# A change to a kernel

A Trainium2 kernel in raw Bass. Each change is traced through the code before it is run; then its result is given, and at the end why.

## The inputs

From the reference program:

~~~python
D_MODEL = 1024
BATCH = 1
SEQ = 256
DEPTH = 1
CHUNK = 64
GLA_HEADS = 4
GLA_DK = 64
GLA_DV = 128
GLA_GATE_RANK = 16
GLA_TAU = 16.0
ATT_HEADS = 8
ATT_DH = 64
IDX_HEADS = 8
IDX_DH = 32
TOPK_MAX = 256
Q_BLOCK = CHUNK
REL_BUCKETS = 32
REL_MAX_DIST = 128
N_GROUPS = 4
EXPERTS_PER_GROUP = 8
N_EXPERTS = N_GROUPS * EXPERTS_PER_GROUP
EXPERT_TOPK = 2
D_EXPERT = 128
EPS = 1e-6
GLA_QK_W = GLA_HEADS * GLA_DK
GLA_V_W = GLA_HEADS * GLA_DV
ATT_W = ATT_HEADS * ATT_DH
IDX_Q_W = IDX_HEADS * IDX_DH
SPLITS = (GLA_QK_W, GLA_QK_W, GLA_V_W, GLA_V_W, GLA_GATE_RANK, ATT_W, ATT_W, ATT_W, IDX_Q_W, IDX_DH, IDX_HEADS, D_MODEL, D_MODEL)
D_IN = 2 * GLA_QK_W + 2 * GLA_V_W + GLA_GATE_RANK + 3 * ATT_W + IDX_Q_W + IDX_DH + IDX_HEADS + 2 * D_MODEL
DEPTH_2 = 2
N_A_LAYERS = DEPTH_2 // 2
N_B_LAYERS = DEPTH_2 - N_A_LAYERS
D_FF = 2816
D_RNN = 1344
N_LRU_BLOCKS = 16
LRU_BLOCK = D_RNN // N_LRU_BLOCKS
CONV_WIDTH = 4
LRU_C = 8.0
N_HEADS = 16
HEAD_DIM = 64
Q_BLOCK_2 = 128
def setup_inputs(seed=0):
    out = dict(first_inputs(seed))
    for name, value in second_inputs(seed + 1).items():
        if name != "x":
            out[name + "_2"] = value
    return out
def setup_inputs(seed=0):
    import zlib
    import numpy as np
    out = dict(_drawn_inputs(seed))
    spreads = {}
    factors = {'g_gla': 4.161,
     'g_q': 8.0,
     'g_k': 8.0,
     'b_re': 8.0,
     'rg_b_a_2': 21.656,
     'rg_b_x_2': 8.0,
     'rel_bias': 3.267,
     'b_rg': 6.391,
     'ffn1_post_g_2': 2.727,
     'ffn2_post_g_2': 3.395,
     'kv_norm_g_2': 2.914}
    for name, (base, spread) in spreads.items():
        noise = np.random.default_rng([zlib.crc32(name.encode()), seed]).standard_normal(out[name].shape)
        drawn = base * np.exp(spread * noise) if base else spread * noise
        out[name] = jnp.asarray(drawn.astype(out[name].dtype))
    for name, factor in factors.items():
        out[name] = (out[name] * factor).astype(out[name].dtype)
    return out
~~~

## The kernel

This version passes the check below. Parts that the changes do not touch are left out, as marked.

~~~python
from contextlib import ExitStack
import numpy as np
import concourse.bass as bass
from concourse import mybir
F32 = mybir.dt.float32
F32R = mybir.dt.float32r
I32 = mybir.dt.int32
ALU = mybir.AluOpType
ACT = mybir.ActivationFunctionType
AX_X = mybir.AxisListType.X
P = 128
D = 1024
T = 256
NT = T // P
KT = D // P
CH = 64
EPS = 1e-6
RING = 6
PIECE = 1024
WID = 512
C_QA, C_KA, C_VA, C_RA, C_AL = 0, 256, 512, 1024, 1536
C_QB, C_KB, C_VB, C_QI, C_KI, C_WI, C_GA = 1552, 2064, 2576, 3088, 3344, 3376, 3384
MIXW = C_GA
D_IN = C_GA + 2 * D
E_N = 32
# ... lines 26 to 29 left out
RB, RN, RG = 112, 3, 4
# ... lines 31 to 44 left out
def shape_constants():
# ... lines 46 to 77 left out
    first = np.zeros((E_N, 256), np.float32)
# ... lines 79 to 86 left out
        self.fills, self.real, self.start = [0] * RING, [], {}
# ... lines 88 to 98 left out
PLAN = Plan()
# ... lines 100 to 116 left out
RG_CHUNKS = [(RNN * z + c * WID, min(WID, RNN - c * WID)) for z in (1, 0) for c in range(3)]
# ... lines 118 to 121 left out
def two_blocks(nc, A, consts, out):
    with ExitStack() as ctx:
# ... lines 124 to 129 left out
        def sem(name):
            return ctx.enter_context(nc.semaphore(name))
        ps = ctx.enter_context(nc.psum_tensor("ps", [P, 8, 512], F32))
        raw = sb("raw", [RING, PIECE])
        w_hi = sb("w_hi", [RING, PIECE], F32R)
        w_lo = sb("w_lo", [RING, PIECE], F32R)
        x_res = sb("x_res", [NT, D])
# ... lines 137 to 139 left out
        xT_hi, xT_lo = xT_both[:, 0], xT_both[:, 1]
        hid_hi = sb("hid_hi", [2, T], F32R)
        hid_lo = sb("hid_lo", [2, T], F32R)
# ... lines 143 to 151 left out
        const_in = sem("const_in")
        x_in = sem("x_in")
        small_in = sem("small_in")
        raw_in = [sem(f"raw_in{i}") for i in range(RING)]
        hi_done = sem("hi_done")
        lo_done = sem("lo_done")
        used = sem("used")
        evicted = sem("evicted")
        x_ready = sem("x_ready")
        x_part = sem("x_part")
        y_gained = sem("y_gained")
        norm_ssq = sem("norm_ssq")
        norm_sqrt = sem("norm_sqrt")
        norm_rstd = sem("norm_rstd")
        norm_diag = sem("norm_diag")
        norm_rb = sem("norm_rb")
        norm_tr = sem("norm_tr")
        gate_scaled = sem("gate_scaled")
        gate_sum = sem("gate_sum")
        up_sum = sem("up_sum")
        kq_evicted = sem("kq_evicted")
        norm_hi = sem("norm_hi")
        xT_ready = sem("xT_ready")
        silu_done = sem("silu_done")
        hid_mul = sem("hid_mul")
        hid_scl = sem("hid_scl")
        hid_cmb = sem("hid_cmb")
        hid_hi_ok = sem("hid_hi_ok")
        hid_ready = sem("hid_ready")
        y_ssq = sem("y_ssq")
# ... lines 182 to 187 stand in the diff
        act_chain = sem("act_chain")
        names = {}
        def sig(name):
            if name not in names:
                names[name] = sem(name)
            return names[name]
        def C(name, rows=P):
            lo, hi = CONST[name]
            return con[0:rows, lo:hi]
# ... lines 197 to 211 left out
        S_RSTD = sm(2)
        S_SQRT = sm(2)
        S_YSQRT = sm(2)
        S_WARM = sm(1)
        S_YSQ = sm(4)
        S_YB = sm(2)
# ... lines 218 to 227 left out
        RT = RN * RG
        S_CONVW, S_CONVB, S_LAM, S_BA, S_BX, S_SP = sm(4 * RT), sm(RT), sm(RT), sm(RT), sm(RT), sm(RT)
        def s_(at, n=1, parts=P):
            return small[0:parts, at:at + n]
# ... lines 232 to 237 left out
        M_BIAS = take(8 * T)
        bias = ar(M_BIAS, 8 * T).rearrange("p (h j) -> p h j", h=8)
# ... lines 240 to 287 left out
        m_hi = [(m01_hi, m01_hi, xT_hi, xT_hi)[g][0:RB, RN * (g % 2):RN * (g % 2) + RN, :] for g in range(RG)]
        m_lo = [(m01_lo, m01_lo, xT_lo, xT_lo)[g][0:RB, RN * (g % 2):RN * (g % 2) + RN, :] for g in range(RG)]
# ... lines 290 to 306 left out
        oT_hi = over("oT_hi", [KT, T], F32R, "xn", 0)
        oT_lo = over("oT_lo", [KT, T], F32R, "sq", 0)
        wf_hi = sb("wf_hi", [KT, 16], F32R)
        wf_lo = sb("wf_lo", [KT, 16], F32R)
        X_AT = {1: 2, 2: 4, 3: 6, 4: 8, 5: 10, 6: 10, 7: 12, 8: 14}
        X_FINAL = 2 * 7
        X_PART = {1: 1, 2: 3, 3: 5, 4: 6, 5: 7, 7: 8, 8: 9}
# ... lines 314 to 345 left out
        def _(sp):
# ... lines 347 to 433 left out
            for t in range(NT):
                for h in range(2):
                    r = slice(h * WID, (h + 1) * WID)
                    sp.wait_ge(x_ready, X_FINAL + 2 * t + h + 1)
                    sp.dma_start(out2[:, t, r], x_res[:, t, r]).then_inc(sig("out_done"), 16)
            sp.wait_ge(sig("out_done"), 64)
        @block.gpsimd
        def _(pool):
# ... lines 442 to 449 left out
            pool.wait_ge(used, 3)
# ... lines 451 to 481 left out
            for j in range(6):
                if j:
                    pool.wait_ge(post_used, j)
                pool.dma_start(g_post[:], posts[j % 3][j // 3:j // 3 + 1, :].broadcast_to([P, D])).then_inc(post_in, 16)
                if j == 3:
                    pool.wait_ge(sig("fc_ok"), 1)
                    pool.dma_start(fk[64:65, :, :], fn).then_inc(sig("fk_rows"), 16)
                    pool.dma_start(fk[65:66, :, :], C("rows", 16)).then_inc(sig("fk_rows"), 16)
                if j == 4:
                    pool.wait_ge(used, PLAN.start["q"])
                    pool.dma_start(fq[64:65, :, :], C("rows", 16)).then_inc(sig("fq_rows"), 16)
                    pool.dma_start(fq[65:66, :, :], fc).then_inc(sig("fq_rows"), 16)
                if j == 0:
                    pool.wait_ge(x_ready, 4)
# ... lines 496 to 506 left out
                if j == 1:
                    pool.wait_ge(x_ready, 8)
                    pool.dma_start(w_f, A["w_fgate_2"].rearrange("(p k) c -> p k c", p=P)).then_inc(sig("wf_in"), 16)
        @block.tensor
        def _(pe):
            def mm3(o, a_hi, a_lo, b_hi, b_lo, start, stop):
                pe.matmul(o, a_hi, b_hi, start=start, stop=False)
                pe.matmul(o, a_hi, b_lo, start=False, stop=False)
                return pe.matmul(o, a_lo, b_hi, start=False, stop=stop)
# ... lines 516 to 519 left out
                              stop=not add_zeros)
            WARM = {1: (2, 2, 8), 2: (0, 0, 0), 3: (2, 2, 0), 4: (2, 3, 2), 5: (2, 3, 2), 7: (2, 3, 2), 8: (2, 3, 2)}
# ... lines 522 to 529 stand in the diff
                for k in range(4):
                    m = pe.transpose(ps[:, 4 + 2 * t + g, k * P:(k + 1) * P], v[:, 4 * g + k, :], ident)
# ... lines 532 to 547 left out
            def token_major(i, bank, k0, kn, cw, first, last, kslot=None, xT=(xT_hi, xT_lo)):
                s = i % RING
                pe.wait_ge(lo_done, i + 1)
# ... lines 551 to 557 left out
                m.then_inc(used, PLAN.step(i))
# ... lines 559 to 563 left out
            def channel_major(s, o, step, xT=(xT_hi, xT_lo)):
# ... lines 565 to 567 left out
                m.then_inc(used, step)
            def channel_major_wide(s, bank, step, both):
# ... lines 570 to 577 left out
                m.then_inc(used, step)
            def first_pair(n, i, outs, steps):
# ... lines 580 to 582 left out
                for z in range(2):
                    pe.wait_ge(lo_done, i + z + 1)
# ... lines 585 to 594 left out
                for z, (hi, lo) in enumerate(views):
                    for k in range(KT):
                        m = pe.matmul(outs[z], hi[:, k, :], xT_lo[:, k, :], start=False, stop=k == KT - 1)
                    m.then_inc(used, steps[z])
            def feed_forward(ph, n, begin, between, after_second=None, both=xT_both, norm_n=None):
                b = PLAN.start[ph]
                c0 = HID0[ph]
                def up(f, i, par, between=None):
                    s = (b + 3 * par) % RING
                    pe.wait_ge(lo_done, i + 1)
# ... lines 605 to 607 left out
                    pe.wait_ge(lo_done, i + 2)
                    channel_major_wide((s + 1) % RING, 6 + par, 1, both)
                def up_narrow(i, par, step):
                    s = (b + 3 * par) % RING
                    xT = (both[:, 0], both[:, 1])
                    pe.wait_ge(lo_done, i + 1)
# ... lines 614 to 631 stand in the diff
                        down(c0 + f + 1, b + 9 + f, f % 2, f == 0, False, s=(b + 9 + f) % RING)
                else:
# ... lines 634 to 641 left out
                with pe.Fori(4 if ph == "moe" else 2, n - 2, 2) as f:
                    for par in range(2):
                        up(None, f * 3 + (b + 3 * par), par)
                        down(f + (c0 + par), f * 3 + (b + 3 * par + 2), 1 - par, False, False)
                f = n - 2
# ... lines 647 to 657 stand in the diff
                    c, k0 = 1 + (i - 3) // 4, 2 * ((i - 3) % 4)
                    if c >= 2 and k0 == 0:
                        pe.wait_ge(evicted, c - 1)
                    token_major(i, lambda t: ps[:, 2 * (c % 2) + t, :], k0, 2, WID, k0 == 0, k0 == 6)
# ... lines 662 to 669 left out
            def qk_transposes(z, bank):
                for a4 in range(4):
                    for t in range(NT):
                        c0 = (C_QB, C_KB)[z] + a4 * P
# ... lines 674 to 679 left out
            for t in range(NT):
                pe.wait_ge(xT_ready, 2 * t + 2)
                for i, (k0, kn) in enumerate(A_KS):
                    pe.wait_ge(lo_done, i + 1)
# ... lines 684 to 687 left out
                    if t:
                        m.then_inc(used, 1)
# ... lines 690 to 704 left out
            pe.matmul(ps[0:8, 5, 0:384], s_(S_REL, 8, 32), C("onehot", 32), start=True, stop=True).then_inc(sig("strip_ps"), 1)
# ... lines 706 to 841 left out
            def mix_transposes(h):
                pe.wait_ge(sig("mixed_ok"), h + 1)
                for t in range(NT):
                    for k in range(4):
# ... lines 846 to 864 stand in the diff
            for t in range(NT):
                out_half(0, t)
            mix_transposes(1)
            for k in (1, 2, 3):
                for t in range(NT):
                    out_half(k, t)
            pe.wait_ge(sig("mixT_ok"), 2)
            for t in range(NT):
# ... lines 873 to 883 stand in the diff
                b = PLAN.start["moe"]
                views = [(slot_view(w_hi, (b + z) % RING, KT, P), slot_view(w_lo, (b + z) % RING, KT, P)) for z in range(2)]
# ... lines 886 to 890 left out
                for z in range(2):
                    pe.wait_ge(lo_done, b + z + 1)
# ... lines 893 to 910 left out
                for z, (hi, lo) in enumerate(views):
                    for k in range(KT):
                        m = pe.matmul(ps[:, z, 0:T], hi[:, k, :], xT_lo[:, k, :], start=False, stop=k == KT - 1)
                    m.then_inc(used, (1, PLAN.step(b + 1))[z])
                def one_up(i, bank):
                    pe.wait_ge(lo_done, i + 1)
# ... lines 917 to 970 left out
            def rg_gates(g):
# ... lines 972 to 974 left out
                for z, w, ready in ((0, rg_wa, "r_ps"), (1, rg_wx, "i_ps")):
# ... lines 976 to 979 left out
                    for j in range(RN):
                        terms = ((0, 1), (1, 0, 2), (2, 1))[j]
                        for i in terms:
                            c1 = min(BAND[i][1], (j + 1) * RB)
                            at = BAND_AT[i] + j * RB - BAND[i][0]
# ... lines 985 to 1007 stand in the diff
                    cw = RG_CHUNKS[c][1]
                    if c >= 2 and k0 == 0:
                        pe.wait_ge(evicted, EV_RG + c - 1)
                    token_major(PLAN.start["rgin"] + q, lambda t: ps[:, 2 * (c % 2) + t, 0:cw], k0, kn, cw,
# ... lines 1012 to 1014 left out
            def rounded(t, g):
                pe.wait_ge(norm_hi, 4 * 3 + 2 * t + g + 1)
                for q in (2 * g, 2 * g + 1):
                    pe.wait_ge(lo_done, PLAN.start["rgin"] + q + 1)
# ... lines 1019 to 1030 left out
            for t in range(NT):
                pe.wait_ge(xT_ready, 4 * 3 + 2 * t + 2)
                for q in range(4):
# ... lines 1034 to 1036 left out
                    if t:
                        m.then_inc(used, 1)
# ... lines 1039 to 1056 left out
            rg_out(0)
            rg_gates(3)
            rg_out(1, (0,))
            gate_transposes(2)
# ... lines 1061 to 1068 stand in the diff
            spread(5, 7)
            for j in range(2, 8):
                pe.wait_ge(lo_done, b + j + 1)
# ... lines 1072 to 1089 left out
            def q_half(j, half):
                i = PLAN.start["q"] + j
                s = i % RING
                if half == 0:
                    pe.wait_ge(lo_done, i + 1)
# ... lines 1095 to 1100 left out
                if half:
                    m.then_inc(used, 1)
# ... lines 1103 to 1130 left out
            def fo_transposes(b, h):
                pe.wait_ge(sig("oa_ok"), 2 + b + 1)
                pe.wait_ge(sig("pT_ok"), 8 + h)
                for k in range(2):
                    for t in range(NT):
# ... lines 1136 to 1158 stand in the diff
                q_half(2, half)
            q_half(3, 0)
# ... lines 1161 to 1179 left out
            o_half(3, 1)
            fpv(15)
# ... lines 1182 to 1190 stand in the diff
            ch = [0]
            def link(ins):
                ch[0] += 1
                ins.then_inc(act_chain, 1)
                act.wait_ge(act_chain, ch[0])
            def hi(i, cols=PIECE, parts=P):
                if i >= len(PLAN.real) or not PLAN.real[i]:
                    return
                act.wait_ge(raw_in[i % RING], 16 * PLAN.real[i])
                if i >= RING:
                    act.wait_ge(used, i - RING + 1)
                act.activation(w_hi[0:parts, i % RING, 0:cols], raw[0:parts, i % RING, 0:cols], ACT.Copy)\
                    .then_inc(hi_done, PLAN.step(i))
            def gained(n, groups=range(4)):
                for j in groups:
                    t, g = j // 2, j % 2
                    act.wait_ge(norm_tr, 4 * n + j + 1)
                    for k in range(4):
                        m = act.activation(XT[n][0][:, 4 * g + k, t * P:(t + 1) * P], ps[:, 4 + j, k * P:(k + 1) * P], ACT.Copy,
# ... lines 1210 to 1215 stand in the diff
                act.activation(s_(S_SQRT + t), s_(S_SSQ + t), ACT.Sqrt, bias=C("eps"), scale=1.0 / D)\
                    .then_inc(norm_sqrt, 1)
# ... lines 1218 to 1247 left out
            def silu(count, par):
                act.wait_ge(gate_scaled, count)
                act.activation(sil[:, par, :], sil[:, par, :], ACT.Silu).then_inc(silu_done, 1)
            def hi_at(s, w_raw, w_used):
                act.wait_ge(raw_in[s], w_raw)
                act.wait_ge(used, w_used)
                act.activation(w_hi[:, s, :], raw[:, s, :], ACT.Copy).then_inc(hi_done, 1)
            def feed_forward(ph, n):
                b, c0 = PLAN.start[ph], HID0[ph]
# ... lines 1257 to 1278 left out
                silu(c0 + f + 1, f % 2)
                for i in range(b + 3 * n + 1, b + 3 * n + 1 + 3):
                    hi(i)
# ... lines 1282 to 1299 stand in the diff
                    hi(i, kn * cw)
                    i += 1
# ... lines 1302 to 1306 left out
            def evict(c, dst, f=ACT.Copy):
                act.wait_ge(used, 3 + 4 * c)
# ... lines 1309 to 1314 left out
            act.wait_ge(used, 3)
# ... lines 1316 to 1350 left out
            act.activation(ez, ez, ACT.Ln, bias=1.0).then_inc(sig("l_ok"), 1)
# ... lines 1352 to 1358 left out
            act.activation(s_(S_DEC, 8), ps[:, 7, 0:8], ACT.Exp, scale=1.0 / 16).then_inc(sig("ek_ok"), 1)
# ... lines 1360 to 1485 left out
            def rg_evict(c):
                act.wait_ge(used, PLAN.start["rgin"] + sum(len(k_groups(RG_CHUNKS[q][1])) for q in range(c + 1)))
                if c == 0:
                    act.wait_ge(norm_rstd, R_AT[3])
                c0, cw = RG_CHUNKS[c]
# ... lines 1491 to 1580 left out
            for h in range(2):
                act.wait_ge(used, b + 8 + 4 * (h + 1))
                for t in range(NT):
                    m = act.activation(fv[:, t, h * WID:(h + 1) * WID], ps[:, 2 * h + t, :], ACT.Copy,
                                       scale=s_(S_RSTD + t))
# ... lines 1586 to 1629 left out
        def _(dve):
            ch = [0]
            def link(ins):
                ch[0] += 1
                ins.then_inc(dve_chain, 1)
                dve.wait_ge(dve_chain, ch[0])
# ... lines 1636 to 1708 left out
            def weighted(f):
# ... lines 1710 to 1712 left out
                dve.tensor_copy(hid_hi[:, f, :], hid[:, f, :]).then_inc(hid_hi_ok, 1)
                dve.wait_ge(hid_hi_ok, f + 1)
                dve.tensor_tensor(hid_lo[:, f, :], hid[:, f, :], hid_hi[:, f, :].bitcast(F32), ALU.subtract)\
                    .then_inc(hid_ready, 1)
            def hidden(w_silu, w_used, par, e, cnt, cmb, bank, beside=None, both=None, free=None):
                dve.wait_ge(silu_done, w_silu)
                dve.tensor_tensor(sil[:, par, :], sil[:, par, :], rb[:], ALU.mult).then_inc(hid_scl, 1)
# ... lines 1720 to 1726 left out
                if both is None:
                    dve.wait_ge(used, w_used)
                    dve.tensor_tensor(hid[:, par, :], sil[:, par, :], ps[:, bank, 0:T], ALU.mult).then_inc(hid_mul, 1)
                else:
                    dve.wait_ge(used, w_used)
# ... lines 1732 to 1734 left out
                    dve.tensor_tensor(hid[:, par, :], sil[:, par, :], hid[:, par, :], ALU.mult).then_inc(hid_mul, 1)
                dve.wait_ge(hid_mul, cnt)
                if free is not None:
                    dve.wait_ge(used, free)
                dve.tensor_copy(hid_hi[:, par, :], hid[:, par, :]).then_inc(hid_hi_ok, 1)
                dve.wait_ge(hid_hi_ok, cnt)
                dve.tensor_tensor(hid_lo[:, par, :], hid[:, par, :], hid_hi[:, par, :].bitcast(F32), ALU.subtract)\
                    .then_inc(hid_ready, 1)
            def feed_forward(ph, n, norm_n, beside=None, low=False):
                b, c0, moe = PLAN.start[ph], HID0[ph], ph == "moe"
# ... lines 1745 to 1785 left out
                with dve.Fori(4 if moe else 2, n - 2, 2) as f:
                    i0 = dve.snap(f * 3 + b)
                    for par in range(2):
                        for j in range(3):
                            off = 3 * par + 3 + j
                            lo_at((b + off) % RING, i0 + (off + 1))
                            if j == 1:
                                scale_gate(i0 + (3 * par + 1), par, 4 + par, dve.snap(f + (w0 + par)))
                        c = dve.snap(f + (c0 + par + 1))
                        e = dve.snap(f + par) if moe else None
                        hidden(c, i0 + (3 * par + 2), par, e, c, c, 6 + par, None, dve.snap(f + (w0 + par)))
# ... lines 1797 to 1831 stand in the diff
                    link(dve.scalar_tensor_tensor(t1, t1, -0.5 * post, m, ALU.mult, ALU.mult))
                    dve.scalar_tensor_tensor(s_(S_YR + t), t1, 1.5 * post, y, ALU.add, ALU.mult).then_inc(y_rstd, 1)
                    dve.wait_ge(y_rstd, 2 * j + t + 1)
                    dve.wait_ge(y_gained, 4 * j + 2 * t + 2)
                    if j == 5:
                        for h in range(2):
                            r = slice(h * WID, (h + 1) * WID)
                            dve.scalar_tensor_tensor(x_res[:, t, r], xn[:, t, r], s_(S_YR + t), x_res[:, t, r], ALU.mult,
                                                     ALU.add).then_inc(x_ready, 1)
                    elif t == 0:
                        dve.scalar_tensor_tensor(x_res[:, t, :], xn[:, t, :], s_(S_YR + t), x_res[:, t, :], ALU.mult, ALU.add)\
                            .then_inc(x_ready, 1)
                    else:
                        xv = x_res[:, t, :].rearrange("p (c k) -> p c k", k=KT)
                        zv = xn[:, t, :].rearrange("p (c k) -> p c k", k=KT)
                        for g in range(2):
                            r = slice(4 * g, 4 * g + 4)
                            dve.scalar_tensor_tensor(xv[:, :, r], zv[:, :, r], s_(S_YR + t), xv[:, :, r], ALU.mult, ALU.add)\
                                .then_inc(x_ready if g else x_part, 1)
                dve.sem_inc(post_used, 1)
# ... lines 1852 to 1985 left out
            def logits(h):
# ... lines 1987 to 1997 left out
                for t in range(NT):
                    c = slice(0, P) if t == 0 else slice(P, 3 * P)
                    dve.tensor_tensor_reduce(prob[:, h % 4, c], prob[:, h % 4, c], notsel[:, t, 0:(t + 1) * P], -1.0, 3.0e38,
                                             ALU.add, ALU.min, s_(S_MIN + 2 * h + t)).then_inc(sig("nl_ok"), 1)
# ... lines 2002 to 2010 left out
            def oa_remainder(z):
                dve.wait_ge(sig("oaT_hi"), z + 1)
                r = slice(4 + 2 * z, 6 + 2 * z)
                dve.tensor_tensor(xT_lo[:, r, :].rearrange("p k t -> p (k t)"), ps[:, 5, :],
                                  xT_hi[:, r, :].rearrange("p k t -> p (k t)").bitcast(F32), ALU.subtract).then_inc(sig("oaT_ok"), 1)
# ... lines 2016 to 2029 left out
            for h in range(2):
                r = slice(h * WID, (h + 1) * WID)
                dve.wait_ge(evicted, 8 + h)
                dve.wait_ge(used, B + 2 * (h + 1))
# ... lines 2034 to 2037 left out
            def mix(h):
                r = slice(h * WID, (h + 1) * WID)
                dve.wait_ge(evicted, 10 + h)
                dve.wait_ge(used, B + 4 + 2 * (h + 1))
                link(dve.tensor_tensor(sq[:, :, r], ps[:, 6 - 2 * h:8 - 2 * h, :], gate[:, :, D + h * WID:D + (h + 1) * WID],
                                       ALU.mult))
                dve.tensor_tensor(xn[:, :, r], xn[:, :, r], sq[:, :, r], ALU.add).then_inc(sig("mixed_ok"), 1)
# ... lines 2045 to 2055 left out
            los(53, 54)
            mix_remainder(1)
# ... lines 2058 to 2064 stand in the diff
            dve.wait_ge(sig("logits_ps"), 1)
            for t in range(NT):
                m = dve.scalar_tensor_tensor(lg[:, t, :], ps[:, 3, 64 * t:64 * t + 36], s_(S_RSTD + t), s_(S_BR, 36),
                                             ALU.mult, ALU.add)
# ... lines 2069 to 2112 left out
            link(dve.tensor_tensor(o1, o1, o2, ALU.add))
            for t in range(NT):
                m = dve.tensor_tensor(rt[18 + t][:, 0:32].rearrange("p (g e) -> p g e", g=4),
                                      o1[:, t].unsqueeze(1).broadcast_to([P, 4, 8]),
                                      v2(4, 4)[:, t].unsqueeze(2).broadcast_to([P, 4, 8]), ALU.mult)
# ... lines 2118 to 2124 stand in the diff
                dve.wait_ge(sig("lam_exp"), 1)
                link(dve.tensor_scalar(s2, y, 2.0, None, ALU.add))
                link(dve.reciprocal(s2, s2))
                link(dve.tensor_tensor(s1, y, s2, ALU.mult))
                link(dve.tensor_tensor(s2, s1, s1, ALU.mult))
                link(dve.tensor_scalar(acc, s2, 2.0 / 17, 2.0 / 15, ALU.mult, ALU.add))
                for k in range(13, 0, -2):
                    link(dve.tensor_tensor(acc, acc, s2, ALU.mult))
                    link(dve.tensor_scalar(acc, acc, 2.0 / k, None, ALU.add))
                link(dve.tensor_tensor(acc, acc, s1, ALU.mult))
                link(dve.tensor_scalar(s1, s_(S_LAM, RT, RB), -1.0, 0.0, ALU.mult, ALU.max))
# ... lines 2136 to 2142 stand in the diff
                    if q < len(RG_PIECES):
                        c, _, kn = RG_PIECES[q]
                        lo(PLAN.start["rgin"] + q, kn * RG_CHUNKS[c][1])
                    else:
                        lo(PLAN.start["rgin"] + q, PIECE, RB)
# ... lines 2148 to 2173 left out
            def one_minus(g):
                dve.wait_ge(sig("exps_ok"), g + 1)
                dve.scalar_tensor_tensor(tv, qv, 1.0, tv, ALU.add, ALU.mult).then_inc(sig("om_ok"), 1)
# ... lines 2177 to 2189 left out
            def hidden_lo(g):
                dve.wait_ge(sig("rgm_hi"), g + 1)
                dve.tensor_tensor(m_lo[g], hv[g % 2], m_hi[g].bitcast(F32), ALU.subtract).then_inc(sig("rgm_ok"), 1)
# ... lines 2193 to 2225 left out
            gated(3)
            rg_los(32, 33)
# ... lines 2228 to 2237 stand in the diff
            dve.tensor_tensor(wf_lo[:], w_f, wf_hi[:].bitcast(F32), ALU.subtract).then_inc(sig("wf_ok"), 1)
            dve.wait_ge(norm_rb, RB_AT[5])
            for j in range(8):
                lo(b + 4 + j)
                dve.wait_ge(used, b + j + 1)
# ... lines 2243 to 2248 left out
            dve.tensor_scalar(fz, fz, s_(S_BF, 1, 16), None, ALU.add).then_inc(sig("fz_ok"), 1)
# ... lines 2250 to 2254 left out
            def forget_operands():
# ... lines 2256 to 2258 left out
                link(dve.tensor_tensor(fz, fz, fe, ALU.subtract))
                link(dve.tensor_tensor_scan(fc, C("rows", 16), fz, 0.0, ALU.mult, ALU.add))
# ... lines 2261 to 2267 stand in the diff
                dve.wait_ge(used, b + j + 1)
                for e in range(2):
                    r = slice(64 * e, 64 * e + 64)
# ... lines 2271 to 2273 left out
            def mask(h):
# ... lines 2275 to 2277 left out
                for t in range(NT):
                    c = slice(0, P) if t == 0 else slice(P, 3 * P)
                    j0 = P if t == 0 else 0
                    dve.tensor_tensor_reduce(fP[:, h % 4, c], ps[:, 6 + h % 2, c], C("causal")[:, j0:T], -1.0, 3.0e38,
                                             ALU.add, ALU.min, s_(S_MIN + 2 * h + t)).then_inc(sig("nl_ok"), 1)
# ... lines 2283 to 2298 left out
            for h in range(16):
# ... lines 2300 to 2309 left out
                elif h > 1 and h % 2 == 0:
                    lo(PLAN.start["o"] + h // 2 - 1)
            lo(PLAN.start["o"] + 7)
            att_out(dve, link, 3)
# ... lines 2314 to 2323 stand in the diff
        'ffn2_w_gate_2', 'ffn2_w_up_2', 'ffn2_w_down_2', 'ffn2_post_g_2', 'rg_w_in_2', 'rg_conv_w_2',
        'rg_conv_b_2', 'rg_w_a_2', 'rg_b_a_2', 'rg_w_x_2', 'rg_b_x_2', 'rg_lambda_2', 'rg_w_out_2', 'kv_norm_g_2',
# ... lines 2326 to 2345 left out
~~~

## The check

Each version is built for the chip and then run in the instruction-level simulator with its race detector on. The run must end, and the outputs must be finite and agree with the reference within bounds. A version can fail by a data race, a semaphore race, a deadlock, NaN or inf, wrong values, a read of memory that it has not written, or a refusal by the build. The simulator fills memory that was never written with NaN and refuses most reads of bytes that still belong to an earlier tile. The race detector takes semaphore waits and drains, with what follows from them, as order. Queue order serves between TensorE's matmuls and transposes, except in the row-tile case below; on another engine it does not order a compute instruction's write after an earlier compute instruction's read, whatever the distance. It also counts as data races, when nothing orders them, two engines on one PSUM bank and 32-partition quadrant, reads included; two matmuls from different row tiles of one tiling mode into one bank and quadrant; and two Pool instructions in which different Q7 cores both read or both write the same 16 partitions, the cores being counted from each operand's start partition. A wait on an engine's compute instruction covers its earlier compute instructions. Most reads of SBUF or PSUM bytes last written under another tensor's name are refused, padding included.

## Change 1, to the kernel above

~~~diff
--- before.py
+++ after.py
@@ -182,6 +182,7 @@
         y_sqrt = sem("y_sqrt")
         y_rstd = sem("y_rstd")
         y0_done = sem("y0_done")
+        y_half = sem("y_half")
         post_in = sem("post_in")
         post_used = sem("post_used")
         dve_chain = sem("dve_chain")
@@ -522,8 +523,11 @@
             def norm_group(n, t, g):
                 if n == 0:
                     pe.wait_ge((x_in, sig("x1_in"))[t], 16)
-                elif g == 0 and (n < 3 or t and n != 6):
-                    pe.wait_ge(x_part, X_PART[n] + t * (n < 3))
+                elif n < 3:
+                    pe.wait_ge(x_part, X_PART[n] + t)
+                    pe.wait_ge(x_ready, X_AT[n] - 1 + t)
+                elif g == 0 and t and n != 6:
+                    pe.wait_ge(x_part, X_PART[n])
                 else:
                     pe.wait_ge(x_ready, X_AT[n] - 1 + t)
                 v = x_res[:, t, :].rearrange("p (c k) -> p k c", k=KT)
@@ -614,18 +618,20 @@
                     channel_major(s, ps[:, 4 + par, 0:T], 1, xT)
                     pe.wait_ge(lo_done, i + 2)
                     channel_major((s + 1) % RING, ps[:, 6 + par, 0:T], step, xT)
-                def down(hc, i, par, first, last, s=None, tiles=range(NT)):
+                def down_part(s, par, t, h, first, last):
+                    c = slice(t * P, (t + 1) * P)
+                    r = slice(h * WID, (h + 1) * WID)
+                    return mm3(ps[:, 2 * t + h, :], hid_hi[:, par, c], hid_lo[:, par, c],
+                               w_hi[:, s, r], w_lo[:, s, r], first, last)
+                def down(hc, i, par, first, last, s=None):
                     if s is None:
                         s = (b + 3 * (1 - par) + 2) % RING
                     pe.wait_ge(hid_ready, hc)
                     pe.wait_ge(lo_done, i + 1)
-                    for t in tiles:
-                        c = slice(t * P, (t + 1) * P)
+                    for t in range(NT):
                         for h in range(2):
-                            r = slice(h * WID, (h + 1) * WID)
-                            m = mm3(ps[:, 2 * t + h, :], hid_hi[:, par, c], hid_lo[:, par, c],
-                                    w_hi[:, s, r], w_lo[:, s, r], first, last)
-                    m.then_inc(used if 1 in tiles else sig("half_down") if not last else y0_done, 1)
+                            m = down_part(s, par, t, h, first, last)
+                    m.then_inc(used, 1)
                 if ph == "moe":
                     begin()
                     for f in range(3):
@@ -647,11 +653,19 @@
                 up(None, f * 3 + b, 0)
                 down(f + c0, f * 3 + b + 2, 1, False, False)
                 up_narrow(f * 3 + b + 3, 1, 1)
-                s = (b + 3 * n) % RING
-                down(c0 + n - 1, b + 3 * n - 1, 0, False, False, tiles=(0,))
-                down(c0 + n, b + 3 * n, 1, False, True, s=s, tiles=(0,))
-                down(c0 + n - 1, b + 3 * n - 1, 0, False, False, tiles=(1,))
-                down(c0 + n, b + 3 * n, 1, False, True, s=s, tiles=(1,))
+                s0, s1 = (b + 3 * n - 1) % RING, (b + 3 * n) % RING
+                pe.wait_ge(hid_ready, c0 + n - 1)
+                pe.wait_ge(lo_done, b + 3 * n)
+                for h in range(2):
+                    down_part(s0, 0, 0, h, False, False)
+                pe.wait_ge(hid_ready, c0 + n)
+                pe.wait_ge(lo_done, b + 3 * n + 1)
+                down_part(s1, 1, 0, 0, False, True).then_inc(y_half, 1)
+                down_part(s1, 1, 0, 1, False, True).then_inc(y0_done, 1)
+                down_part(s0, 0, 1, 0, False, False)
+                down_part(s1, 1, 1, 0, False, True).then_inc(y_half, 1)
+                down_part(s0, 0, 1, 1, False, False).then_inc(used, 1)
+                down_part(s1, 1, 1, 1, False, True).then_inc(used, 1)
             pe.wait_ge(sig("ident_in"), 16)
             def in_pieces(*pieces):
                 for i in pieces:
@@ -846,19 +860,21 @@
                         m = pe.transpose(ps[:, 6 - 2 * h + t, k * P:(k + 1) * P],
                                          xn[:, t, h * WID + k * P:h * WID + (k + 1) * P], ident)
                 m.then_inc(sig("mixT_ps"), 1)
-            def out_half(k, t):
+            def out_part(k, t, h):
                 i = PLAN.start["out"] + k
                 s = i % RING
                 c = slice(t * P, (t + 1) * P)
+                r = slice(h * WID, (h + 1) * WID)
                 pe.wait_ge(lo_done, i + 1)
-                for h in range(2):
-                    r = slice(h * WID, (h + 1) * WID)
-                    m = mm3(ps[:, 2 * t + h, :], xT_hi[:, k, c], xT_lo[:, k, c], w_hi[:, s, r], w_lo[:, s, r],
-                            k == 0, k == KT - 1)
-                if t:
+                m = mm3(ps[:, 2 * t + h, :], xT_hi[:, k, c], xT_lo[:, k, c], w_hi[:, s, r], w_lo[:, s, r],
+                        k == 0, k == KT - 1)
+                if t and h:
                     m.then_inc(used, 1)
                 elif k == KT - 1:
-                    m.then_inc(sig("out0_done"), 1)
+                    m.then_inc(y_half if h == 0 else sig("out0_done"), 1)
+            def out_half(k, t):
+                for h in range(2):
+                    out_part(k, t, h)
             mix_transposes(0)
             branch(7)
             pe.wait_ge(sig("mixT_ok"), 1)
@@ -873,11 +889,12 @@
                 out_half(4, t)
             for k in (5, 6, 7):
                 out_half(k, 0)
-            out_half(5, 1)
-            out_half(6, 1)
+            for k in (5, 6, 7):
+                out_part(k, 1, 0)
             for g in range(2):
                 norm_group(1, 0, g)
-            out_half(7, 1)
+            for k in (5, 6, 7):
+                out_part(k, 1, 1)
             def routed(k, xT, w, start, stop):
                 return pe.matmul(ps[0:36, 2, 0:T], w[:, k, :], xT[:, k, :], start=start, stop=stop)
             def moe_begin():
@@ -985,23 +1002,38 @@
                             m = pe.matmul(ps[0:c1 - j * RB, 4 + 2 * z + j // 2, (j % 2) * T:(j % 2 + 1) * T],
                                           w[:, g, at:at + c1 - j * RB], cv[:, i, :], start=i == j, stop=i == terms[-1])
                     m.then_inc(sig(ready), 1)
+            def rg_part(g, j, t, h):
+                b = RN * g + j
+                i = PLAN.start["rgout"] + b
+                s = i % RING
+                pe.wait_ge(lo_done, i + 1)
+                c = slice(t * P, (t + 1) * P)
+                r = slice(h * WID, (h + 1) * WID)
+                return mm3(ps[:, 2 * t + h, :], m_hi[g][:, j, c], m_lo[g][:, j, c],
+                           w_hi[0:RB, s, r], w_lo[0:RB, s, r], b == 0, b == RT - 1)
             def rg_out(g, tiles=range(RN), tokens=range(NT)):
                 pe.wait_ge(sig("rgm_ok"), g + 1)
                 for j in tiles:
-                    b = RN * g + j
-                    i = PLAN.start["rgout"] + b
-                    s = i % RING
-                    pe.wait_ge(lo_done, i + 1)
                     for t in tokens:
-                        c = slice(t * P, (t + 1) * P)
                         for h in range(2):
-                            r = slice(h * WID, (h + 1) * WID)
-                            m = mm3(ps[:, 2 * t + h, :], m_hi[g][:, j, c], m_lo[g][:, j, c],
-                                    w_hi[0:RB, s, r], w_lo[0:RB, s, r], b == 0, b == RT - 1)
+                            m = rg_part(g, j, t, h)
                     if 1 in tokens:
                         m.then_inc(used, 1)
-                if 1 not in tokens:
-                    m.then_inc(y0_done, 1)
+            def rg_out_last():
+                g = RG - 1
+                pe.wait_ge(sig("rgm_ok"), g + 1)
+                for j in range(RN):
+                    for h in range(2):
+                        m = rg_part(g, j, 0, h)
+                        if j == RN - 1:
+                            m.then_inc((y_half, y0_done)[h], 1)
+                for h in range(2):
+                    for j in range(RN):
+                        m = rg_part(g, j, 1, h)
+                        if h:
+                            m.then_inc(used, 1)
+                        elif j == RN - 1:
+                            m.then_inc(y_half, 1)
             def rg_in(first, last):
                 for q in range(first, last + 1):
                     c, k0, kn = RG_PIECES[q]
@@ -1061,8 +1093,7 @@
             rg_out(1, (1, 2))
             gate_transposes(3)
             rg_out(2)
-            rg_out(3, tokens=(0,))
-            rg_out(3, tokens=(1,))
+            rg_out_last()
             feed_forward("ffn1", FT, None, lambda: spread(4, 3), norm_n=4)
             b = PLAN.start["kv"]
             first_pair(5, b, (ps[:, 0, 0:T], ps[:, 1, 0:T]), (1, 1))
@@ -1136,23 +1167,26 @@
                         m = pe.transpose(ps[:, 5, (2 * k + t) * P:(2 * k + t + 1) * P],
                                          fo[:, t, (2 * b + k) * P:(2 * b + k + 1) * P], ident)
                 m.then_inc(sig("oaT_ps"), 1)
+            def o_part(k, t, h):
+                i = PLAN.start["o"] + k
+                s = i % RING
+                c = slice(t * P, (t + 1) * P)
+                r = slice(h * WID, (h + 1) * WID)
+                m = mm3(ps[:, 2 * t + h, :], oT_hi[:, k, c], oT_lo[:, k, c], w_hi[:, s, r], w_lo[:, s, r],
+                        k == 0, k == KT - 1)
+                if t and h:
+                    m.then_inc(used, 1)
+                elif k == KT - 1:
+                    m.then_inc(y0_done if h else y_half, 1)
             def o_half(k, t):
                 i = PLAN.start["o"] + k
-                s = i % RING
                 if t == 0:
                     pe.wait_ge(lo_done, i + 1)
                     pe.wait_ge(sig("oaT_ok"), 2 + k // 2 + 1)
                     if k == 0:
                         pe.wait_ge(kq_evicted, 16)
-                c = slice(t * P, (t + 1) * P)
                 for h in range(2):
-                    r = slice(h * WID, (h + 1) * WID)
-                    m = mm3(ps[:, 2 * t + h, :], oT_hi[:, k, c], oT_lo[:, k, c], w_hi[:, s, r], w_lo[:, s, r],
-                            k == 0, k == KT - 1)
-                if t:
-                    m.then_inc(used, 1)
-                elif k == KT - 1:
-                    m.then_inc(y0_done, 1)
+                    o_part(k, t, h)
             first_pair(7, PLAN.start["q"], (ps[:, 0, 0:T], ps[:, 1, 0:T]), (1, 1))
             spread(7, 5)
             for half in range(2):
@@ -1182,9 +1216,12 @@
             for t in range(NT):
                 o_half(4, t)
             fo_transposes(3, 16)
-            for t in range(NT):
-                for k in (5, 6, 7):
-                    o_half(k, t)
+            for k in (5, 6, 7):
+                o_half(k, 0)
+            o_half(5, 1)
+            for h in range(2):
+                for k in (6, 7):
+                    o_part(k, 1, h)
             feed_forward("ffn3", FT, None, lambda: spread(8, 3), norm_n=8)
         @block.scalar
         def _(act):
@@ -1210,6 +1247,8 @@
                                            scale=gcol[:, n, 4 * g + k:4 * g + k + 1])
                     m.then_inc(norm_hi, 1)
             def statistics(n, t):
+                if n in (1, 2):
+                    act.wait_ge(x_part, X_PART[n] + t)
                 act.wait_ge(*(((x_in, sig("x1_in"))[t], 16) if n == 0 else (x_ready, X_AT[n] - 1 + t)))
                 act.activation(sq[:, t, :], x_res[:, t, :], ACT.Square, accum_out=s_(S_SSQ + t)).then_inc(norm_ssq, 1)
                 act.wait_ge(norm_ssq, R_AT[n] - 1 + t)
@@ -1282,18 +1321,19 @@
             def y_squares(j, w, half):
                 sqrt_table()
                 for t in range(NT):
-                    if t == 0:
-                        act.wait_ge(y0_done, half)
-                    else:
-                        act.wait_ge(used, w)
                     for h in range(2):
-                        if h and t == 0:
-                            act.wait_ge(y_gained, 4 * j + 1)
+                        if h == 0:
+                            act.wait_ge(y_half, 4 + 2 * j + t + 1)
+                        elif t == 0:
+                            act.wait_ge(y0_done, half)
+                        else:
+                            act.wait_ge(used, w)
                         act.activation(sq[:, t, h * WID:(h + 1) * WID], ps[:, 2 * t + h, :], ACT.Square,
                                        accum_out=s_(S_YSQ + 2 * t + h)).then_inc(y_ssq, 1)
-                    act.wait_ge(y_ssq, 4 * j + 2 * t + 2)
-                    link(act.activation(s_(S_YB + t), s_(S_YSQ + 2 * t + 1), ACT.Identity, bias=C("eps"), scale=1.0 / D))
-                    act.activation(s_(S_YSQRT + t), s_(S_YSQ + 2 * t), ACT.Sqrt, bias=s_(S_YB + t), scale=1.0 / D)\
+                        act.wait_ge(y_ssq, 4 * j + 2 * t + h + 1)
+                        if h == 0:
+                            link(act.activation(s_(S_YB + t), s_(S_YSQ + 2 * t), ACT.Identity, bias=C("eps"), scale=1.0 / D))
+                    act.activation(s_(S_YSQRT + t), s_(S_YSQ + 2 * t + 1), ACT.Sqrt, bias=s_(S_YB + t), scale=1.0 / D)\
                         .then_inc(y_sqrt, 1)
             def split_chunk(i, cw):
                 for k0, kn in k_groups(cw):
@@ -1797,35 +1837,30 @@
                 step(n - 2, [b + 3 * n - 3, b + 3 * n - 2, b + 3 * n - 1])
                 step(n - 1, [b + 3 * n], lambda: lo(b + 3 * n + 1))
                 lo(b + 3 * n + 2)
-            def residual(w, first):
+            def residual(w, first, half):
                 for t in range(NT):
-                    if t == 0:
-                        dve.wait_ge(first, 1)
-                    else:
-                        dve.wait_ge(used, w)
-                    xv = x_res[:, t, :].rearrange("p (a c k) -> p a c k", a=2, k=KT)
-                    yv = ps[:, 2 * t:2 * t + 2, :].rearrange("p a (c k) -> p a c k", k=KT)
-                    for g in range(2):
-                        r = slice(4 * g, 4 * g + 4)
-                        dve.tensor_tensor(xv[:, :, :, r], yv[:, :, :, r], xv[:, :, :, r], ALU.add)\
-                            .then_inc(x_ready if g else x_part, 1)
-            def post_norm(j, w, y0, half):
+                    for h in range(2):
+                        if h == 0:
+                            dve.wait_ge(y_half, half + t + 1)
+                        elif t == 0:
+                            dve.wait_ge(first, 1)
+                        else:
+                            dve.wait_ge(used, w)
+                        r = slice(h * WID, (h + 1) * WID)
+                        dve.tensor_tensor(x_res[:, t, r], ps[:, 2 * t + h, :], x_res[:, t, r], ALU.add)\
+                            .then_inc(x_ready if h else x_part, 1)
+            def post_norm(j, half):
                 dve.wait_ge(post_in, 16 * (j + 1))
                 post = 0.5 if half else 1.0
                 m, y, t1 = s_(S_TMP), s_(S_TMP + 32), s_(S_TMP + 64)
                 for t in range(NT):
-                    if t == 0:
-                        dve.wait_ge(y0_done, y0)
-                    else:
-                        dve.wait_ge(used, w)
-                    for h in ((0, 1) if t else (1, 0)):
-                        if t or h == 0:
-                            dve.wait_ge(y_ssq, 4 * j + 2 * t + h + 1)
+                    for h in range(2):
+                        dve.wait_ge(y_ssq, 4 * j + 2 * t + h + 1)
                         dve.tensor_tensor(xn[:, t, h * WID:(h + 1) * WID], ps[:, 2 * t + h, :], g_post[:, h * WID:(h + 1) * WID],
                                           ALU.mult).then_inc(y_gained, 1)
-                    dve.wait_ge(y_ssq, 4 * j + 2 * t + 2)
-                    link(dve.tensor_scalar(m, s_(S_YSQ + 2 * t + 1), 1.0 / D, EPS, ALU.mult, ALU.add))
-                    link(dve.scalar_tensor_tensor(m, s_(S_YSQ + 2 * t), 1.0 / D, m, ALU.mult, ALU.add))
+                        if h == 0:
+                            link(dve.tensor_scalar(m, s_(S_YSQ + 2 * t), 1.0 / D, EPS, ALU.mult, ALU.add))
+                    link(dve.scalar_tensor_tensor(m, s_(S_YSQ + 2 * t + 1), 1.0 / D, m, ALU.mult, ALU.add))
                     dve.wait_ge(y_sqrt, 2 * j + t + 1)
                     link(dve.reciprocal(y, s_(S_YSQRT + t)))
                     link(dve.tensor_tensor(t1, y, y, ALU.mult))
@@ -2058,7 +2093,7 @@
             los(55, 56, 57, 58)
             lo(PLAN.start["moe"])
             lo(PLAN.start["moe"] + 1)
-            residual(PLAN.start["moe"], sig("out0_done"))
+            residual(PLAN.start["moe"], sig("out0_done"), 0)
             norm(1)
             for q in (3, 4):
                 lo(PLAN.start["moe"] + q)
@@ -2118,7 +2153,7 @@
             m.then_inc(sig("comb_ok"), 1)
             lo(PLAN.start["moe"] + 6)
             feed_forward("moe", E_N, 1)
-            residual(PLAN.start["ffn0"], y0_done)
+            residual(PLAN.start["ffn0"], y0_done, 2)
             norm(2, ahead=(PLAN.start["ffn0"] + 3,))
             def softplus():
                 y, s1, s2, acc = (s_(S_SP, RT, RB), s_(S_TMP, RT, RB), s_(S_TMP + 32, RT, RB), s_(S_TMP + 64, RT, RB))
@@ -2136,7 +2171,7 @@
                 link(dve.tensor_tensor(acc, acc, s1, ALU.add))
                 dve.tensor_scalar(y, acc, -8.0, None, ALU.mult).then_inc(sig("sp_ok"), 1)
             feed_forward("ffn0", FT, 2, softplus, low=True)
-            post_norm(0, PLAN.start["rgin"], 2, True)
+            post_norm(0, True)
             norm(3, first=(PLAN.start["rgin"] + 2, PLAN.start["rgin"] + 3))
             def rg_los(first, last):
                 for q in range(first, last + 1):
@@ -2228,10 +2263,10 @@
             hidden_lo(3)
             lo(PLAN.start["ffn1"])
             lo(PLAN.start["ffn1"] + 1)
-            post_norm(1, PLAN.start["ffn1"], 3, False)
+            post_norm(1, False)
             norm(4, ahead=(PLAN.start["ffn1"] + 3,))
             feed_forward("ffn1", FT, 4, low=True)
-            post_norm(2, PLAN.start["kv"], 4, True)
+            post_norm(2, True)
             norm(5, ahead=(PLAN.start["kv"] + 2, PLAN.start["kv"] + 3))
             b = PLAN.start["kv"]
             dve.wait_ge(sig("wf_hi"), 1)
@@ -2261,7 +2296,7 @@
                 dve.tensor_scalar(fn, fc, -1.0, None, ALU.mult).then_inc(sig("fc_ok"), 1)
             forget_operands()
             feed_forward("ffn2", FT, 5)
-            post_norm(3, PLAN.start["q"], 5, True)
+            post_norm(3, True)
             norm(7, ahead=(PLAN.start["q"] + 2, PLAN.start["q"] + 3))
             b = PLAN.start["q"]
             def q_evict(j):
@@ -2314,10 +2349,10 @@
             fo_remainder(3)
             lo(PLAN.start["ffn3"])
             lo(PLAN.start["ffn3"] + 1)
-            post_norm(4, PLAN.start["ffn3"], 6, False)
+            post_norm(4, False)
             norm(8, ahead=(PLAN.start["ffn3"] + 3,))
             feed_forward("ffn3", FT, 8, low=True)
-            post_norm(5, len(PLAN.real), 7, True)
+            post_norm(5, True)
 _INS = ['x', 'g_mix', 'w_in', 'w_alpha2', 'b_alpha', 'g_gla', 'w_br_gla', 'g_q', 'g_k', 'rel_bias', 'w_br_att', 'w_out',
         'g_ffn', 'w_rg', 'b_rg', 'w_re', 'b_re', 'w_gate', 'w_up', 'w_down', 'ffn1_pre_g_2', 'ffn1_w_gate_2',
         'ffn1_w_up_2', 'ffn1_w_down_2', 'ffn1_post_g_2', 'mix_pre_g_2', 'mix_post_g_2', 'ffn2_pre_g_2',
~~~

### Trace

1. The hunks in order:
 - New semaphore `y_half`.
 - `norm_group` waits for n < 3 become `x_part` and `x_ready`.
 - `down` is split into `down_part`; the feed-forward tail is reordered over banks 0-3 (`used`, `y_half`, `y0_done`; `half_down` goes).
 - `out_half` is split into `out_part`, and the order around `norm_group(1, 0, g)` changes.
 - `rg_part` and `rg_out_last` replace the two `rg_out(3, ...)` calls.
 - `o_part` splits `o_half`, with a new order for k = 5, 6, 7.
 - ACT: `statistics` gets an `x_part` wait. `y_squares` works half by half on `sq`, `S_YSQ`, `S_YB`.
 - DVE: `residual` works bank by bank. `post_norm` loses its `y0_done`/`used` waits and swaps the roles of the two `S_YSQ` columns. The call sites are adapted.

2. `y_half` count. Each stage gives two PE increments, t = 0 then t = 1: out 1, 2; moe 3, 4; ffn0 5, 6; rgout 7, 8; ffn1 9, 10; ffn2 11, 12; o 13, 14; ffn3 15, 16. `residual(..., 0)` waits 1, 2 and `residual(..., 2)` waits 3, 4. `y_squares` waits `4 + 2 * j + t + 1`: j=0 gives 5, 6; j=1 gives 7, 8; j=4 gives 13, 14; j=5 gives 15, 16. All agree. Only PE increments it, and matmuls complete in program order, so no other increment can meet a wait. `y0_done` is still one per stage: moe 1, ffn0 2, rg 3, ffn1 4, ffn2 5, o 6, ffn3 7.

3. Feed-forward tail. n is 32 for moe and 2816/128 = 22 for the others, both even. The old slot was (b+5) % 6; the new s0 = (b+3n-1) % 6 is the same because 3n is a multiple of 6. Waits: `hid_ready` c0+n-1 with `lo_done` b+3n, then c0+n with b+3n+1, as in the old `down` calls. Banks: 0 gets s0 then s1, 1 gets s0 then s1, then 2, then 3. Each bank gets both contributions, closed by `last=True`. Is s0 released too early? Its last reader is `down_part(s0, 0, 1, 1, ...)`, which carries the `used` increment itself. s1 is released by its own last reader. Two increments before, two now. `half_down` has no waiter in the printed lines; unprinted ones cannot be checked.

4. Readers against PE in that tail. After `y_half` for t = 0, PE writes bank 1 while ACT reads bank 0. For t = 1, PE writes bank 3 while bank 2 is read. PSUM has to be kept apart by bank × quadrant (the Trainium skill, "PSUM — Partial Sum Buffer"), and here the banks differ.

5. ACT against DVE in the post norm. ACT squares bank 2t+h and increments `y_ssq` to 4j+2t+h+1; DVE waits exactly that before reading the same bank. ACT then goes on to another bank. The removed `y_gained` wait had served the old order, in which DVE took bank 1 first for t = 0. DVE now always follows ACT, so no bank is shared. The removed `y0_done`/`used` waits follow through ACT: PE, `y_half` or `y0_done`/`used`, ACT, `y_ssq`, DVE.

6. Statistics arithmetic. `S_YB` = ysq0/D + eps, after `y_ssq` 4j+2t+1 and linked. The Sqrt reads `S_YSQ + 2 * t + 1` after 4j+2t+2, waited at h = 1 inside the loop. DVE: m = ysq0/D + EPS, linked, then m += ysq1/D, linked. The sum is the same. Is m overwritten at t = 1 while still read? Its last t = 0 reader is the linked `scalar_tensor_tensor(t1, t1, -0.5 * post, m, ...)`. Closed. Does softplus still hold S_TMP? Its products with `s2` are linked. Both chains keep their number of links.

7. `residual` and x counts. t=0: bank 0 gives `x_part`, bank 1 gives `x_ready`; t=1 likewise. Thus `x_part` reaches 1, 2 then 3, 4 and `x_ready` 1, 2 then 3, 4. `X_PART[1] + t` = 1, 2; `X_PART[2] + t` = 3, 4; `X_AT[n] - 1 + t` = 1, 2 and 3, 4. The halves are now by column, and a strided transpose of x_res needs both, so the waits on both in `norm_group` for either g are enough. n ≥ 3 keeps its old conditions: t = 1, g = 0 waits `x_part` 5, 6 and so on, n = 6 goes to `x_ready`. `X_FINAL` = 4 + 10 = 14 still holds.

8. Out stage. PE: k 5, 6, 7 at t=0, giving `y_half` 1 and `out0_done` 1; then t=1, h=0, giving `y_half` 2; then `norm_group(1, 0, g)` on banks 4, 5; then t=1, h=1 with three `used` increments. Is there a cycle, since releases of k = 5, 6 now come after a wait on `x_ready` 1? DVE runs `los(55..58)`, so out covers 51..58 and moe = 59. `lo(moe+1)` = 60 needs `hi(60)`, thus `used` ≥ 55, which k = 3 gives. DVE then reaches t = 0 of `residual`, which needs only `y_half` 1 and `out0_done` 1. So `x_ready` 1 arrives with no need of a k = 5 release. t = 1 ends on `used` 59, from `out_part(7, 1, 1)`. No cycle.

9. Does ACT overwrite xT while PE still reads it? `gained(1)` for t = 0 writes columns 0..127 after `norm_tr`; the remaining `out_part(k, 1, 1)` read columns 128..255. All t = 0 reads precede the transposes on PE. Disjoint.

10. rg stage. Group 3 sits in `xT_hi`/`xT_lo`. `rg_out_last` issues 3x2 parts for t=0, 3 for (1,0), 3 for (1,1), and each of the last three increments `used` after the final read of slot j. `b == RT - 1` holds for j = 2 in each bank, so each is closed before its signal. Release need: `lo(ffn1 + 1)` wants `used` ≥ rgout+8; `rg_out(2)` already gives rgout+9. The next norm's transposes follow all rg parts on PE, so xT is not rewritten early.

11. o stage, the sharpest overlap: `oT_hi` lies on `xn` and `oT_lo` on `sq`, offset 0. With 256 elements per k, half (t, h) of `sq`/`xn` covers k = 4t+2h and 4t+2h+1. For t=0, h=0 (k 0, 1) and h=1 (k 2, 3), PE has finished those k for both tokens before the k = 5..7 series. For t=1, h=0 the writes land on k 4, 5, after `y_half` 14. Could PE still read k = 5? `o_half(5, 1)` does both halves before the loop, so only `o_part(6, 1, 1)` and `o_part(7, 1, 1)` remain, on k 6, 7. Half (1,1), on k 6, 7, waits `used` after both. DVE's `xn` write waits the matching `y_ssq`. Closed.

12. `o_part` counts. t and h give `used` once per k; k = 7 gives `y_half` at (0,0) and (1,0), `y0_done` at (0,1). The slots for k 6, 7 are released at their last read. The `lo_done` wait at t = 0 covers the t = 1 parts.

13. Reuse across stages. `S_YSQ`, `S_YB` and `sq` are next written after the following stage's `y_half`. PE reaches that only after the earlier DVE `x_ready`, which follows `y_sqrt` and the linked reads. `sil` and `hid` accesses keep their waits. No new operand kind appears; one semaphore is added and `half_down` removed, so the number does not grow by the printed lines.

14. Weighing: no fault was met. The riskiest new access is ACT and DVE writing `sq`/`xn` half (1,0) over `oT_lo`/`oT_hi` while PE finishes k 6, 7; the line `o_half(5, 1)` ahead of the h loop closes it. Next comes the delayed release in the out stage, closed by the counts in step 8. What remains is risk in omitted lines, such as a waiter on `half_down`. The forecast is that the version passes.

Verdict before the run: it passes the check (chance of passing: 88 in 100).

### Result

The version passed the check. It also gave the right result on a Trainium2 chip.

## Why change 1 passed

A near version read memory that it had not written, or went out of bounds:

~~~text
RuntimeError: Attempt to read data for sbuf tensor oT_lo_56 (id: 32) accessed memory that's potentially conflicting with
  - sq (line 127, 
~~~

From that version to this one:

~~~diff
--- before.py
+++ after.py
@@ -1219,6 +1219,7 @@
             for k in (5, 6, 7):
                 o_half(k, 0)
+            o_half(5, 1)
             for h in range(2):
-                for k in (5, 6, 7):
+                for k in (6, 7):
                     o_part(k, 1, h)
             feed_forward("ffn3", FT, None, lambda: spread(8, 3), norm_n=8)
~~~

The sharpest place is the end of the o stage. `oT_lo` lies over `sq` and `oT_hi` over `xn`, both at offset 0. At 256 elements per k, half (1, 0) of `sq` is elements 1024 to 1535, which is exactly k = 4 and 5 of `oT_lo`. `y_squares` now squares that half into `sq` as soon as `y_half` reaches 14, which `o_part(7, 1, 0)` gives. PE must therefore have made its last reads of k = 4 and 5 by then. `o_half(4, t)` covers k = 4 for both tokens. `o_half(5, 1)` does both column halves of k = 5 before the h loop, so only k = 6 and 7 are read later, and `y_squares` writes their half (1, 1) only after `act.wait_ge(used, w)`.

The near version lacks that line and loops over k = 5, 6, 7. Its `o_part(5, 1, 1)` comes after the increment that frees ACT, so PE reads k = 5 of `oT_lo` when `sq` may already hold squares. The message names this pair of tensors, a read of `oT_lo_56` against `sq`; the exact instruction is likely `o_part(5, 1, 1)`. The deciding rule is the check's: most reads of bytes last written under another tensor's name are refused, and this matmul's is one. The same order would let the chip multiply overwritten values (not run).

The trace in hindsight. The forecast was right. Step 11 decided it: it asked "Could PE still read k = 5?" and closed it with `o_half(5, 1)`, the very line that the near version lacks. One statement is false: step 13 says that `sq` is next written after the following stage's `y_half`, but `statistics` writes `sq[:, t, :]` for the norm in between. That does no harm here, since it first waits for the `x_ready` of that token tile, which DVE gives after its waits on `y_ssq` and `y_sqrt`. Recounted: `y_half` 13 and 14 for j = 4, k 4 and 5 in half (1, 0), slot (b + 5) % 6, `used` 55 for piece 60. Step 8 rested on an inference that out covers 51 to 58, since the plan's lines are left out; step 9 assumed that norm 1 writes the `xT` buffers; step 3 left open an unprinted waiter on `half_down`. The pass settles these doubts for the simulator, and the correct chip run agrees.

To carry over. When a completion signal is moved earlier, to one half of an output, and its consumer writes a buffer laid over the producer's operands, map that half onto the operand indices and check that every read of those indices is issued before the signal, including reads for the other half.
